# Broadcasting the first RMSNorm gain on chip: one-row load, PE spread into PSUM, renumbered gain waits

A Trainium2 kernel in raw Bass, reviewed for correctness before it was run.

## The reference

~~~python
import jax, jax.numpy as jnp
from jax import lax
import numpy as np
D_MODEL = 1024
BATCH = 1
SEQ = 512
DEPTH = 1
D_PLE = 256
D_MIX = 2 * D_MODEL
GM_WIDTH = D_MIX // 2
GM_HEADS = 8
GM_HEAD_DIM = GM_WIDTH // GM_HEADS
GM_CHUNK = 128
SSD_WIDTH = D_MIX - GM_WIDTH
SSD_HEAD_DIM = 64
SSD_HEADS = SSD_WIDTH // SSD_HEAD_DIM
SSD_GROUPS = 2
SSD_HEADS_PER_GROUP = SSD_HEADS // SSD_GROUPS
SSD_STATE = 128
SSD_CONV = 4
SSD_CHUNK = 128
D_FF = 4 * D_MODEL
EPS = 1e-6
GM_COLS = 2 * GM_WIDTH
SSD_CONV_CH = SSD_WIDTH + 2 * SSD_GROUPS * SSD_STATE
SSD_COLS = SSD_WIDTH + SSD_CONV_CH + SSD_HEADS
D_IN_PROJ = GM_COLS + SSD_COLS
kernel_name = "hybrid_gmlp_ssd_parallel_heads"
def rmsnorm(x, g):
    xf = x.astype(jnp.float32)
    y = xf * lax.rsqrt(jnp.mean(xf * xf, axis=-1, keepdims=True) + EPS)
    return (y * g.astype(jnp.float32)).astype(x.dtype)
def gmlp_chunk_mixer(uv, v_norm_g, ws, bs, out_norm_g):
    b, s, _ = uv.shape
    nc = s // GM_CHUNK
    uv = jax.nn.gelu(uv, approximate=False)
    u = uv[..., :GM_WIDTH].reshape(b, nc, GM_CHUNK, GM_HEADS, GM_HEAD_DIM)
    v = uv[..., GM_WIDTH:].reshape(b, s, GM_HEADS, GM_HEAD_DIM)
    v = rmsnorm(v, v_norm_g.reshape(GM_HEADS, GM_HEAD_DIM))
    v = v.reshape(b, nc, GM_CHUNK, GM_HEADS, GM_HEAD_DIM)
    causal = jnp.tril(jnp.ones((GM_CHUNK, GM_CHUNK), dtype=bool))
    w = jnp.where(causal[None], ws, jnp.zeros_like(ws))
    mixed = jnp.einsum('hts,bcshp->bcthp', w, v) + bs.T[None, None, :, :, None]
    y = (u * mixed).reshape(b, s, GM_WIDTH)
    return rmsnorm(y, out_norm_g)
def causal_depthwise_conv(x, w, bias):
    out = lax.conv_general_dilated(
        x, w[:, None, :], window_strides=(1,), padding=[(SSD_CONV - 1, 0)],
        dimension_numbers=('NWC', 'WIO', 'NWC'), feature_group_count=x.shape[-1])
    return out + bias
def ssd_chunked_scan(x, dt, A, B, C):
    b, s, G, R, P = x.shape
    N = B.shape[-1]
    nc, L = s // SSD_CHUNK, SSD_CHUNK
    x = x.reshape(b, nc, L, G, R, P)
    dt = dt.reshape(b, nc, L, G, R)
    B = B.reshape(b, nc, L, G, N)
    C = C.reshape(b, nc, L, G, N)
    cs = jnp.cumsum(dt * A, axis=2)
    x_dt = x * dt[..., None].astype(x.dtype)
    seg = cs[:, :, :, None] - cs[:, :, None, :]
    causal = jnp.tril(jnp.ones((L, L), dtype=bool))[:, :, None, None]
    lmat = jnp.exp(jnp.where(causal, seg, -jnp.inf)).astype(x.dtype)
    cb = jnp.einsum('bclgn,bcsgn->bclsg', C, B)
    y_diag = jnp.einsum('bclsgr,bcsgrp->bclgrp', cb[..., None] * lmat, x_dt)
    decay_states = jnp.exp(cs[:, :, -1:] - cs).astype(x.dtype)
    states = jnp.einsum('bclgn,bclgr,bclgrp->bcgrpn', B, decay_states, x_dt)
    chunk_decay = jnp.exp(cs[:, :, -1]).astype(x.dtype)
    def step(carry, inp):
        st, dec = inp
        return carry * dec[..., None, None] + st, carry
    init = jnp.zeros((b, G, R, P, N), dtype=states.dtype)
    _, prev = lax.scan(step, init, (jnp.moveaxis(states, 1, 0), jnp.moveaxis(chunk_decay, 1, 0)))
    prev = jnp.moveaxis(prev, 0, 1)
    y_off = jnp.einsum('bclgn,bcgrpn,bclgr->bclgrp', C, prev, jnp.exp(cs).astype(x.dtype))
    return (y_diag + y_off).reshape(b, s, G, R, P)
def ssd_mixer(zxbcdt, conv_w, conv_b, dt_bias, a_log, d_skip, norm_g):
    b, s, _ = zxbcdt.shape
    z = zxbcdt[..., :SSD_WIDTH]
    xbc = zxbcdt[..., SSD_WIDTH:SSD_WIDTH + SSD_CONV_CH]
    dt_raw = zxbcdt[..., SSD_WIDTH + SSD_CONV_CH:]
    xbc = jax.nn.silu(causal_depthwise_conv(xbc, conv_w, conv_b))
    xs = xbc[..., :SSD_WIDTH].reshape(b, s, SSD_GROUPS, SSD_HEADS_PER_GROUP, SSD_HEAD_DIM)
    Bm = xbc[..., SSD_WIDTH:SSD_WIDTH + SSD_GROUPS * SSD_STATE].reshape(b, s, SSD_GROUPS, SSD_STATE)
    Cm = xbc[..., SSD_WIDTH + SSD_GROUPS * SSD_STATE:].reshape(b, s, SSD_GROUPS, SSD_STATE)
    dt = jax.nn.softplus(dt_raw.astype(jnp.float32) + dt_bias.astype(jnp.float32))
    dt = dt.reshape(b, s, SSD_GROUPS, SSD_HEADS_PER_GROUP)
    A = -jnp.exp(a_log.astype(jnp.float32)).reshape(SSD_GROUPS, SSD_HEADS_PER_GROUP)
    y = ssd_chunked_scan(xs, dt, A, Bm, Cm)
    y = y + d_skip.reshape(SSD_GROUPS, SSD_HEADS_PER_GROUP)[:, :, None] * xs
    y = y.reshape(b, s, SSD_WIDTH) * jax.nn.silu(z)
    gw = SSD_WIDTH // SSD_GROUPS
    y = rmsnorm(y.reshape(b, s, SSD_GROUPS, gw), norm_g.reshape(SSD_GROUPS, gw))
    return y.reshape(b, s, SSD_WIDTH)
def setup_inputs(seed: int = 0) -> dict:
    key = jax.random.key(seed)
    ks = jax.random.split(key, 24)
    f32 = jnp.float32
    nrm = lambda k, shape, scale: jax.random.normal(k, shape, f32) * scale
    gain = lambda k, shape: 1.0 + 0.05 * jax.random.normal(k, shape, f32)
    dt_init = jnp.exp(jax.random.uniform(ks[14], (DEPTH, SSD_HEADS), f32,
                                         np.log(1e-3).astype(np.float32), np.log(1e-1).astype(np.float32)))
    return {
        "x": jax.random.normal(ks[0], (BATCH, SEQ, D_MODEL), f32),
        "p": jax.random.normal(ks[1], (DEPTH, BATCH, SEQ, D_PLE), f32),
        "norm_mix_g": gain(ks[2], (DEPTH, D_MODEL)),
        "w_in": nrm(ks[3], (DEPTH, D_MODEL, D_IN_PROJ), D_MODEL ** -0.5),
        "gm_v_norm_g": gain(ks[4], (DEPTH, GM_WIDTH)),
        "gm_ws": nrm(ks[5], (DEPTH, GM_HEADS, GM_CHUNK, GM_CHUNK), GM_CHUNK ** -0.5),
        "gm_bs": gain(ks[6], (DEPTH, GM_HEADS, GM_CHUNK)),
        "gm_out_norm_g": gain(ks[7], (DEPTH, GM_WIDTH)),
        "ssd_conv_w": nrm(ks[8], (DEPTH, SSD_CONV, SSD_CONV_CH), SSD_CONV ** -0.5),
        "ssd_conv_b": nrm(ks[9], (DEPTH, SSD_CONV_CH), 0.02),
        "ssd_dt_bias": dt_init + jnp.log(-jnp.expm1(-dt_init)),
        "ssd_a_log": jnp.log(jax.random.uniform(ks[10], (DEPTH, SSD_HEADS), f32, 1.0, 16.0)),
        "ssd_d": gain(ks[11], (DEPTH, SSD_HEADS)),
        "ssd_norm_g": gain(ks[12], (DEPTH, SSD_WIDTH)),
        "w_out": nrm(ks[13], (DEPTH, D_MIX, D_MODEL), D_MIX ** -0.5),
        "norm_mlp_g": gain(ks[15], (DEPTH, D_MODEL)),
        "w_ff1": nrm(ks[16], (DEPTH, D_MODEL, D_FF), D_MODEL ** -0.5),
        "w_ff2": nrm(ks[17], (DEPTH, D_FF, D_MODEL), D_FF ** -0.5),
        "ple_norm_g": gain(ks[18], (DEPTH, D_MODEL)),
        "w_ple_gate": nrm(ks[19], (DEPTH, D_MODEL, D_MODEL), D_MODEL ** -0.5),
        "w_ple_proj": nrm(ks[20], (DEPTH, D_PLE, D_MODEL), D_PLE ** -0.5),
        "final_norm_g": gain(ks[21], (D_MODEL,)),
    }
def reference(x, p, norm_mix_g, w_in, gm_v_norm_g, gm_ws, gm_bs, gm_out_norm_g,
              ssd_conv_w, ssd_conv_b, ssd_dt_bias, ssd_a_log, ssd_d, ssd_norm_g,
              w_out, norm_mlp_g, w_ff1, w_ff2, ple_norm_g, w_ple_gate, w_ple_proj,
              final_norm_g):
    h = x
    for i in range(DEPTH):
        proj = rmsnorm(h, norm_mix_g[i]) @ w_in[i]
        y_a = gmlp_chunk_mixer(proj[..., :GM_COLS], gm_v_norm_g[i], gm_ws[i], gm_bs[i],
                               gm_out_norm_g[i])
        y_b = ssd_mixer(proj[..., GM_COLS:], ssd_conv_w[i], ssd_conv_b[i], ssd_dt_bias[i],
                        ssd_a_log[i], ssd_d[i], ssd_norm_g[i])
        h = h + jnp.concatenate([y_a, y_b], axis=-1) @ w_out[i]
        hid = jax.nn.relu(rmsnorm(h, norm_mlp_g[i]) @ w_ff1[i])
        h = h + (hid * hid) @ w_ff2[i]
        gate = jax.nn.sigmoid(rmsnorm(h, ple_norm_g[i]) @ w_ple_gate[i])
        h = h + gate * (p[i] @ w_ple_proj[i])
    return rmsnorm(h, final_norm_g)
_drawn_inputs = setup_inputs
def setup_inputs(seed=0):
    import zlib
    import numpy as np
    out = dict(_drawn_inputs(seed))
    spreads = {}
    factors = {'gm_v_norm_g': 4.006, 'ssd_conv_b': 3.87, 'ple_norm_g': 25.791, 'gm_bs': 5.083}
    for name, (base, spread) in spreads.items():
        noise = np.random.default_rng([zlib.crc32(name.encode()), seed]).standard_normal(out[name].shape)
        drawn = base * np.exp(spread * noise) if base else spread * noise
        out[name] = __import__('jax').numpy.asarray(drawn.astype(out[name].dtype))
    for name, factor in factors.items():
        out[name] = (out[name] * factor).astype(out[name].dtype)
    return out
~~~

## The kernel before

This version passed the check below.

Parts that the change does not touch are left out, as marked.

~~~python
from contextlib import ExitStack
import concourse.bass as bass
from concourse import mybir
P = 128
F32 = mybir.dt.float32
F32R = mybir.dt.float32r
ALU = mybir.AluOpType
ACT = mybir.ActivationFunctionType
AX = mybir.AxisListType
V, X, BC, U, Z, OUT, PLE, GATE = 0, 2, 4, 5, 7, 9, 13, 14
EPS = 1e-6
WARM = 10
OUT_DVE = 640
TILES = (2, 3, 0, 1)
UNITS = 4
STEPS = 30
FORMS = 11
PRODUCTS = ("B11", "T3", "T2", "T1", "T4", "B21", "B22")
A_FORMS = ("A11", "S3", "S2", "S1", "A22", "A12", "S4")
QUARTER = {"T3": 0, "T1": 0, "B12": 0, "B11": 1, "T2": 1, "T4": 1, "B21": 2, "B22": 3}
SUMS = ("T3", "T2", "T1", "T4")
def build_layer(nc, a, out):
    _, SEQ, D = a["x"].shape
    NS = SEQ // P
    KT = D // P
    W = a["gm_v_norm_g"].shape[1]
    GH = a["gm_ws"].shape[1]
    R = a["ssd_a_log"].shape[1]
    G2 = 2
    RG = R // G2
    HD = W // R
    DF = a["w_ff1"].shape[2]
    NE = DF // 512
# ... lines 34 to 44 left out
    with ExitStack() as ctx:
        def sb(name, shape, dt=F32, where=ctx):
            return where.enter_context(nc.sbuf_tensor(name, shape, dt))
        def sem(name):
            return ctx.enter_context(nc.semaphore(name))
# ... lines 50 to 123 left out
        early_rms = sb("early_rms", [P, 1])
        rstd = sb("rstd", [P, 12])
        v_ssq = sb("v_ssq", [P, NS, GH])
        v_rms = sb("v_rms", [P, NS, GH])
# ... lines 128 to 131 left out
        acc = ctx.enter_context(nc.psum_tensor("acc", [P, 4, 512], F32))
        side = ctx.enter_context(nc.psum_tensor("side", [P, 4, 512], F32))
        cs_dram = nc.dram_tensor("cs_dram", [NS * R, P], F32, kind="Internal").ap()
        ple_dram = nc.dram_tensor("ple_dram", [NS, P, D], F32, kind="Internal").ap()
        w_landed = [sem(f"w_landed{i}") for i in range(4)]
        hi_ready = sem("hi_ready")
        lo_ready = sem("lo_ready")
        acc_full = sem("acc_full")
        act_evac = sem("act_evac")
        dve_evac = sem("dve_evac")
        side_full = [sem(f"side_full{i}") for i in range(4)]
        side_free = [sem(f"side_free{i}") for i in range(4)]
        x_landed = [sem(f"x_landed{i}") for i in range(NS)]
        gain_landed = [sem(f"gain_landed{i}") for i in range(2)]
        rows_landed, small_landed = sem("rows_landed"), sem("small_landed")
        ws_landed = sem("ws_landed")
        p_landed = sem("p_landed")
        ssq_ready, rms_ready = sem("ssq_ready"), sem("rms_ready")
        rstd_ready, xn_ready = sem("rstd_ready"), sem("xn_ready")
        xt_hi = sem("xt_hi")
        consts_ready = sem("consts_ready")
        eps_ready = sem("eps_ready")
        sqrt_loaded = sem("sqrt_loaded")
        dtb_zero = sem("dtb_zero")
        v_sq, v_sum = sem("v_sq"), sem("v_sum")
        v_rms_ready, v_rstd_ready = sem("v_rms_ready"), sem("v_rstd_ready")
        v_scaled, v_ready = sem("v_scaled"), sem("v_ready")
        conv_begun, silu_done = sem("conv_begun"), sem("silu_done")
        conv_step = sem("conv_step")
        wdt_zero, wdt_ready = sem("wdt_zero"), sem("wdt_ready")
        dt_step, dt_exp = sem("dt_step"), sem("dt_exp")
        ea_ready, dt_ready, dA_ready = sem("ea_ready"), sem("dt_ready"), sem("dA_ready")
        cs_ready, cs_stored = sem("cs_ready"), sem("cs_stored")
        seg_landed = [sem(f"seg_landed{i}") for i in range(2)]
        seg_step, seg_ready, xdt_ready, xsd_ready = sem("seg_step"), sem("seg_ready"), sem("xdt_ready"), sem("xsd_ready")
        exp_done, lm_ready = sem("exp_done"), sem("lm_ready")
        ssd_step = sem("ssd_step")
# ... lines 169 to 269 left out
        ADDS = ("T3 right", "T3 above", "T2", "T4", "B21", "B22")
        LAST_ADDS = ("B11 above", "B11 right", "T1 right", "T1 left", "C21", "C12")
        def add_count(u, what):
            return 2 + len(ADDS) * u + ADDS.index(what) + 1
        LO_COUNT = {"A11": 1, "S3": 2, "S2": 3, "S1": 4, "A22": 6, "A12": 6, "S4": 7}
        block = ctx.enter_context(nc.Block())
        @block.sync
        def _(sp):
            def piece(b, p, src, dst, shift=0):
                if not (isinstance(b, int) and b == 0):
                    sp.wait_ge(lo_ready, 4 * (b - 1) + p + 1 + shift)
                sp.dma_start(dst, src).then_inc(w_landed[p], 16)
            def load_k(b, w, c0, shift=0):
                for p in range(4):
                    piece(b, p, w[:, 2 * p:2 * p + 2, bass.ds(c0, 512)], w_raw[:, p], shift)
            def load_rows(b, w, k0, shift=0):
                for p in range(4):
                    piece(b, p, w[:, bass.ds(k0 + p, 1), :],
                          w_raw[:, p].rearrange("p a n -> p (a n)")[:, None, :], shift)
            def load_gain(g, slot):
                sp.dma_start(gain[:, slot, :], g.partition_broadcast(P)).then_inc(gain_landed[slot], 16)
            def load_x(s):
                sp.dma_start(h[:, s, :], x_dram[:, s, :]).then_inc(x_landed[s], 16)
            def first_piece(p):
                piece(0, p, w_in[:, 2 * p:2 * p + 2, W:W + 512], w_raw[:, p])
            load_x(0)
            load_gain(a["norm_mix_g"][0], 0)
            for p in range(3):
                first_piece(p)
            load_x(1)
            first_piece(3)
            load_x(2)
            load_x(3)
            load_k(V + 1, w_in, W + 512)
            cw = a["ssd_conv_w"][0].rearrange("k (i p) -> (k i) p", p=P)
            sp.dma_start(rows[0:48, :], cw).then_inc(rows_landed, 16)
            sp.dma_start(rows[48:60, :], a["ssd_conv_b"][0].rearrange("(i p) -> i p", p=P)).then_inc(rows_landed, 16)
            sp.dma_start(rows[60:68, :], a["gm_bs"][0]).then_inc(rows_landed, 16)
            sp.dma_start(y[:, 0:1, :].rearrange("p a (g s) -> p (a g) s", g=GH),
                         a["gm_ws"][0].rearrange("g t s -> t g s")).then_inc(ws_landed, 16)
            sp.dma_start(a_log[:], a["ssd_a_log"][0].partition_broadcast(P)).then_inc(small_landed, 16)
            sp.dma_start(d_skip[:], a["ssd_d"][0].partition_broadcast(P)).then_inc(small_landed, 16)
            sp.wait_ge(dtb_zero, 1)
            sp.dma_start(dt_b[0:R, :], a["ssd_dt_bias"][0].rearrange("(p o) -> p o", o=1)).then_inc(small_landed, 16)
            sp.dma_start(w_dt[:], w_in[:, :, 4 * W + 512:4 * W + 512 + R]).then_inc(small_landed, 16)
            load_gain(a["gm_v_norm_g"][0], 1)
            for i in range(3):
                load_k(X + i, w_in, 3 * W + 512 * i)
            sp.wait_ge(xn_ready, NS)
            load_gain(a["gm_out_norm_g"][0], 0)
            load_k(U, w_in, 0)
            sp.wait_ge(v_ready, NS)
            load_gain(a["ssd_norm_g"][0], 1)
            load_k(U + 1, w_in, 512)
            for i in range(2):
                load_k(Z + i, w_in, 2 * W + 512 * i)
            load_rows(OUT, w_out, 0)
            sp.wait_ge(ya_norm, NS)
            load_gain(a["norm_mlp_g"][0], 0)
            load_rows(OUT + 1, w_out, 4)
            for s in range(NS):
# ... lines 331 to 413 left out
        def _(pool):
            pool.memset(ident[:], 0.0).then_inc(consts_ready, 1)
            pool.memset(ones[:], 1.0).then_inc(consts_ready, 1)
            pool.wait_ge(consts_ready, 2)
            pool.affine_select(out=ident[:], in_=ident[:], compare_op=ALU.not_equal, fill=1.0, base=0,
                               pattern=[[-1, P]], channel_multiplier=1).then_inc(consts_ready, 1)
            pool.affine_select(out=upper[:], in_=ones[:], compare_op=ALU.is_ge, fill=0.0, base=0,
                               pattern=[[1, P]], channel_multiplier=-1).then_inc(consts_ready, 1)
            pool.affine_select(out=after[:], in_=ones[:], compare_op=ALU.is_ge, fill=0.0, base=-1,
                               pattern=[[-1, P]], channel_multiplier=1).then_inc(consts_ready, 1)
            pool.memset(dt_b[:], 0.0).then_inc(dtb_zero, 1)
            for t in (wdt_hl, wdt_h):
                pool.memset(t[:].bitcast(F32), 0.0).then_inc(wdt_zero, 1)
            for s in range(NS):
                pool.wait_ge(act_evac, 4 + s + 1)
                if s < 2:
                    pool.wait_ge(xn_ready, 3 + s)
                else:
                    pool.wait_ge(v_sum, s - 1)
                pool.tensor_tensor(tmp[:, 2 * (s % 2):2 * (s % 2) + 2, :].rearrange("p a n -> p (a n)"),
                                   h[:, s, :], h[:, s, :], ALU.mult).then_inc(v_sq, 1)
            for s in range(NS):
                if s == 0:
                    pool.wait_ge(gain_landed[1], 16)
                pool.wait_ge(v_scaled, s + 1)
                pool.tensor_tensor(h[:, s, :], h[:, s, :], gain[:, 1, :], ALU.mult).then_inc(v_ready, 1)
            pool.wait_ge(cs_ready, 1)
            for j in range(8):
                g, c = divmod(j, 4)
                heads = slice(g * RG, g * RG + RG)
                sg = seg[:, j % 2]
                pool.wait_ge(seg_landed[j % 2], 16 * (j // 2 + 1))
                pool.tensor_tensor(sg, sg, cs[:, c * R + g * RG:c * R + (g + 1) * RG][:, :, None].broadcast_to(
                    [P, RG, P]), ALU.subtract).then_inc(seg_step, 1)
                pool.wait_ge(seg_step, j + 1)
                pool.tensor_tensor(sg, sg, upper[:, None, :].broadcast_to([P, RG, P]), ALU.mult
                                   ).then_inc(seg_ready, 1)
                if j == 0:
                    for i in range(8):
# ... lines 453 to 460 left out
                pool.tensor_tensor(xdt_v, xs, dt[:, c, heads][:, :, None].broadcast_to([P, RG, HD]),
                                   ALU.mult).then_inc(xdt_ready, 1)
                pool.wait_ge(xdt_ready, 2 * j + 1)
                pool.tensor_tensor(xdd_v, xdt_v, decay[:, 1, c, heads][:, :, None].broadcast_to([P, RG, HD]),
                                   ALU.mult).then_inc(xdt_ready, 1)
                if j == 0:
                    pool.wait_ge(small_landed, 16 * 4)
                pool.tensor_tensor(xs, xs, d_skip[:, heads][:, :, None].broadcast_to([P, RG, HD]),
                                   ALU.mult).then_inc(xsd_ready, 1)
            def t_add(u, name, p):
                at = (slice(None), slice(2 * p, 2 * p + 2))
# ... lines 472 to 494 left out
        def _(act):
            def split_hi(b, p):
# ... lines 497 to 504 left out
                n = 1 if b == PLE else 2
                act.activation(w_hi[:, half, 2 * p:2 * p + n, :], w_raw[:, p, 0:n, :], ACT.Copy).then_inc(hi_ready, 1)
            def sums(n, s):
                i = 4 * n + s
# ... lines 509 to 530 left out
            def xt_evac(n, s):
                hi = a_hi if n == 0 else b_hi
                for q in range(2):
# ... lines 534 to 537 left out
                    act.activation(hi[:, 4 * q:4 * q + 4, c * P:c * P + P],
                                   bank.rearrange("p (k n) -> p k n", k=4), ACT.Copy).then_inc(xt_hi, 1)
            def yt_evac(part, s):
                bank = wait_full(act, ("yt", part, s))
# ... lines 542 to 547 left out
                act.activation(hi[:, 4 * q:4 * q + 4, s * P:s * P + P],
                               bank.rearrange("p (k n) -> p k n", k=4), ACT.Copy).then_inc(yt_hi, 1)
            def split_form(n, p):
                u, j = divmod(n, FORMS)
# ... lines 552 to 556 left out
                else:
# ... lines 558 to 563 left out
                    act.wait_ge(ff_step, form_end(n - 3))
                act.activation(hi[at], src, ACT.Copy).then_inc(form_hi, 1)
            def relu(u, i):
                n = 8 * u + i
# ... lines 568 to 570 left out
                else:
                    wait_filled(act, ("xt", 1, 2 + i, 1))
                act.activation(tmp[:, i % 2, :], acc[:, hid_bank(u, i), :], ACT.Relu).then_inc(relu_done, 1)
            def square(u, i):
                n = 8 * u + i
# ... lines 576 to 580 left out
                dst = a1[:, i, :] if i < 4 else a2[1][:, i - 4, :]
                act.activation(dst, tmp[:, i % 2, :], ACT.Square).then_inc(hid_raw, 1)
            def split_a(u, name):
                if name == "A11":
                    act.wait_ge(hid_raw, 8 * u + 4)
                    act.activation(a11_hi[:], a1[:, :, 0:256], ACT.Copy).then_inc(hid_hi, 1)
                elif name[0] == "A":
                    k = 0 if name == "A2a" else 2
                    act.wait_ge(hid_raw, 8 * u + 8)
                    act.activation(a2[0][:, k:k + 2, :], a2[1][:, k:k + 2, :], ACT.Copy).then_inc(hid_hi, 1)
                else:
                    act.wait_ge(s_raw, 7 * u + {"S3": 1, "S1": 5, "S2": 6, "S4": 7}[name])
# ... lines 593 to 595 left out
                    hi, raw, _ = s_form[int(name[1])]
                    act.activation(hi[:], raw[:], ACT.Copy).then_inc(hid_hi, 1)
            def exp_seg(j):
                if j:
                    wait_filled(act, ("diag", j - 1))
                act.wait_ge(seg_ready, j + 1)
                act.activation(lm[:], seg[:, j % 2], ACT.Exp).then_inc(exp_done, 1)
            def load_seg(j):
                g, c = divmod(j, 4)
                if j == 0:
                    act.wait_ge(cs_stored, 16)
                if j >= 2:
                    act.wait_ge(exp_done, j - 1)
                row = c * R + g * RG
                act.dma_start(seg[:, j % 2].rearrange("p r n -> p (r n)"),
                              cs_dram[row:row + RG, :].rearrange("r n -> (r n)").partition_broadcast(P)
                              ).then_inc(seg_landed[j % 2], 16)
            act.wait_ge(eps_ready, 1)
            act.activation(early_rms[:], eps[:], ACT.Sqrt).then_inc(sqrt_loaded, 1)
            sums(0, 0)
            split_hi(0, 0)
            xt_evac(0, 0)
            split_hi(0, 1)
            split_hi(0, 2)
            sums(0, 1)
            split_hi(0, 3)
            xt_evac(0, 1)
            sums(0, 2)
            sums(0, 3)
            seg_at = {18: 0, 19: 1}
            seg_at.update({17 + 2 * j: j for j in range(2, 8)})
            for t in range(4 * OUT):
                b, s = divmod(t, 4)
                if 1 <= t < 3:
                    xt_evac(0, t + 1)
                if t >= 22 and t % 2 == 0:
# ... lines 632 to 641 left out
                if 10 <= t < 18:
# ... lines 643 to 645 left out
                    ins = act.activation(y[:, :, (t - 10) * P:(t - 10) * P + P],
                                         bank.rearrange("p (c n) -> p c n", c=NS), ACT.Copy)
                    freed(ins, ("xs", t - 10))
                if t == 11:
# ... lines 650 to 701 left out
                if b < X:
                    if t < 4:
                        wait_filled(act, ("xt", 0, s, 1))
                    act.activation(h[:, s, 512 * b:512 * b + 512], acc[:, s, :], ACT.Gelu).then_inc(act_evac, 1)
                elif b < U:
                    i = t - 4 * X
# ... lines 708 to 718 left out
                    else:
                        dst = bcT[:, i - 8, :]
                    act.activation(dst, conv[:, i % 2, :], ACT.Silu, bias=cols[:, 48 + i:49 + i]).then_inc(silu_done, 1)
                elif b < Z:
                    i = t - 4 * U
                    if i < 4:
                        act.wait_ge(v_sum, NS)
                    else:
                        act.wait_ge(ya_mul, i - 3)
                    act.activation(tmp[:, s, :], acc[:, s, :], ACT.Gelu).then_inc(act_evac, 1)
                else:
                    i = t - 4 * Z
                    act.wait_ge(ya_mul, 5 + i) if i < 4 else act.wait_ge(yb_mul, i - 3)
                    act.activation(tmp[:, s, :], acc[:, s, :], ACT.Silu).then_inc(act_evac, 1)
            for i in range(4):
                act.wait_ge(yb_mul, 4 + i + 1)
# ... lines 735 to 742 left out
            for b in range(OUT, OUT + 4):
                for s in range(4):
# ... lines 745 to 752 left out
                    if t == 45:
                        for k in range(2):
                            bank = wait_full(act, ("pt", k))
                            act.activation(p_hi[:, k, :], bank, ACT.Copy).then_inc(pt_hi, 1)
                    if b == OUT + 3:
                        if s >= 2:
                            xt_evac(1, s - 2)
                        sums(1, s)
            for s in range(4):
# ... lines 762 to 770 left out
                act.activation(y[:, s, :].rearrange("p (a n) -> p a n", a=2), acc[:, i:i + 2, :],
                               ACT.Copy).then_inc(act_evac, 1)
                split_form(s // 2, s % 2)
            for u in range(UNITS):
# ... lines 775 to 819 left out
            for i in range(8):
# ... lines 821 to 829 left out
                if i >= 2:
                    act.wait_ge(gated, i - 1)
                act.activation(conv[:, i % 2, :], acc[:, (i + 2) % 4, :], ACT.Sigmoid).then_inc(gate_act, 1)
                if b:
                    act.wait_ge(sqrt_loaded, j + 1)
# ... lines 835 to 848 left out
                if i == 7:
                    act.wait_ge(f_rstd_ready, j + 1)
                    act.wait_ge(h_gain, i + 1)
                    act.activation(y[:, s, OUT_DVE:], y[:, s, OUT_DVE:], ACT.Copy, scale=f_rstd[:, j:j + 1]
                                   ).then_inc(out_act, 1)
        @block.vector
        def _(dve):
            def split_lo(b, p):
                half = b % 2 if b < GATE else 1 - b % 2
                dve.wait_ge(hi_ready, 4 * b + p + 1)
                n = 1 if b == PLE else 2
                dve.tensor_tensor(w_lo[:, half, 2 * p:2 * p + n, :], w_raw[:, p, 0:n, :],
                                  w_hi[:, half, 2 * p:2 * p + n, :].bitcast(F32), ALU.subtract).then_inc(lo_ready, 1)
            def normed(n, s):
                i = 4 * n + s
                dve.wait_ge(rms_ready, i + 1)
                dve.reciprocal(rstd[:, i:i + 1], rms[:, i:i + 1]).then_inc(rstd_ready, 1)
                dve.wait_ge(rstd_ready, i + 1)
                slot, use = ((0, 1), (0, 3), (1, 3))[n]
                c = s if n < 2 else TILES[s]
                if s == 0:
                    dve.wait_ge(gain_landed[slot], 16 * use)
                if n == 0:
                    dst = h[:, s, :]
                else:
                    dst = tmp[:, 2 * (s % 2):2 * (s % 2) + 2, :].rearrange("p a n -> p (a n)")
                dve.scalar_tensor_tensor(dst, h[:, c, :], rstd[:, i:i + 1], gain[:, slot, :], ALU.mult, ALU.mult
                                         ).then_inc(xn_ready, 1)
            def xt_evac(n, s):
                hi, lo = (a_hi, a_lo) if n == 0 else (b_hi, b_lo)
                c = s if n < 2 else TILES[s]
                for q in range(2):
                    name = ("xt", n, s, q)
                    bank = side[:, fills[name][0], :]
                    dve.wait_ge(xt_hi, 8 * n + 2 * s + q + 1)
                    at = (slice(None), slice(4 * q, 4 * q + 4), slice(c * P, c * P + P))
                    dve.tensor_tensor(lo[at], bank.rearrange("p (k n) -> p k n", k=4), hi[at].bitcast(F32),
                                      ALU.subtract).then_inc(side_free[fills[name][0]], 1)
            def yt_evac(part, s, n):
                name = ("yt", part, s)
                bank = side[:, fills[name][0], :]
                hi, lo = (a_hi, a_lo) if part < 2 else (b_hi, b_lo)
# ... lines 891 to 895 left out
            def add_group(b, s):
# ... lines 897 to 903 left out
                hs = h[:, s, :].rearrange("p (a n) -> p a n", a=2)
                dve.tensor_tensor(hs, hs, acc[:, i:i + 2, :], ALU.add).then_inc(dve_evac, 1)
            dve.memset(eps[:], EPS).then_inc(eps_ready, 1)
            normed(0, 0)
# ... lines 908 to 937 left out
            for t in range(4 * OUT):
# ... lines 939 to 986 left out
                if t >= 21 and t % 2 == 1:
# ... lines 988 to 994 left out
                    if c:
                        off = wait_full(dve, ("off", j))
                        ins = dve.tensor_tensor(
                            term.rearrange("p (r d) -> p r d", r=RG), off.rearrange("p (r d) -> p r d", r=RG),
                            decay[:, 0, c, heads][:, :, None].broadcast_to([P, RG, HD]), ALU.mult)
                        freed(ins, ("off", j))
                        wait_free(dve, ("off", j))
# ... lines 1002 to 1006 left out
                    if c < 3:
                        new = wait_full(dve, ("state", j))
                        if c:
                            cv = carry[:].rearrange("p (r d) -> p r d", r=RG)
                            ssd(dve.tensor_tensor(cv, cv, decay[:, 2, c, heads][:, :, None].broadcast_to([P, RG, HD]),
                                                  ALU.mult))
                            ins = dve.tensor_tensor(carry[:], new, carry[:], ALU.add)
                        else:
                            ins = dve.tensor_copy(carry[:], new)
                        freed(ins, ("state", j))
                        wait_free(dve, ("state", j))
                if t == 35:
                    yt_evac(0, 0, 0)
                    yt_evac(0, 1, 1)
                if t == 32:
                    dve.wait_ge(m_rms_ready, 1)
                    dve.reciprocal(m_rstd[:, 0:4], m_rms[:, 0:4]).then_inc(m_rstd_ready, 1)
                    dve.wait_ge(m_rstd_ready, 1)
                    dve.wait_ge(gain_landed[0], 32)
                    for i in range(NS):
                        dve.scalar_tensor_tensor(h[:, i, :], h[:, i, :], m_rstd[:, i:i + 1], gain[:, 0, :],
                                                 ALU.mult, ALU.mult).then_inc(ya_norm, 1)
                if t == 19:
                    mask_cb(0)
                if X <= b < U:
                    i = t - 4 * X
                    dve.wait_ge(conv_begun, i + 1)
                    for k in range(1, 4):
                        w = cols[:, 12 * (3 - k) + i:12 * (3 - k) + i + 1]
                        dst = conv[:, i % 2, k:SEQ]
                        ins = dve.scalar_tensor_tensor(dst, acc[:, s, 0:SEQ - k], w, dst, ALU.mult, ALU.add)
                        if k < 3:
                            ins.then_inc(conv_step, 1)
                            dve.wait_ge(conv_step, 2 * i + k)
                        else:
                            ins.then_inc(dve_evac, 1)
                    if t == 13:
                        dve.wait_ge(dt_exp, 1)
                        chain(dve.tensor_scalar(d[0], d[2], 2.0, None, ALU.add))
                        chain(dve.reciprocal(d[1], d[0]))
                        chain(dve.tensor_tensor(d[2], d[2], d[1], ALU.mult))
                        chain(dve.tensor_tensor(d[0], d[2], d[2], ALU.mult))
                        chain(dve.tensor_scalar(d[1], d[0], 1.0 / 17, None, ALU.mult))
                        for m in (15, 13, 11):
                            chain(dve.scalar_tensor_tensor(d[1], d[1], 1.0 / m, d[0], ALU.add, ALU.mult))
                    if t == 14:
                        for m in (9, 7, 5, 3):
                            chain(dve.scalar_tensor_tensor(d[1], d[1], 1.0 / m, d[0], ALU.add, ALU.mult))
                        chain(dve.scalar_tensor_tensor(d[1], d[1], 1.0, d[2], ALU.add, ALU.mult))
                        dtf = dt[:].rearrange("p c r -> p (c r)")
                        dve.scalar_tensor_tensor(dtf, d[1], 2.0, d[4], ALU.mult, ALU.add).then_inc(dt_ready, 1)
                        dve.wait_ge(dt_ready, 1)
                        dve.wait_ge(ea_ready, 1)
                        ea = e_a[:, None, :].broadcast_to([P, NS, R])
                        dve.scalar_tensor_tensor(dA[:], dt[:], -1.0, ea, ALU.mult, ALU.mult).then_inc(dA_ready, 1)
                    if 9 <= t < 13:
                        hv = h[:, t - 9, :].rearrange("p (g n) -> p g n", g=GH)
                        dve.tensor_tensor(hv, hv, v_rstd[:, t - 9, :][:, :, None].broadcast_to([P, GH, P]),
                                          ALU.mult).then_inc(v_scaled, 1)
                elif U <= b < Z:
                    i = t - 4 * U
                    dve.wait_ge(*emptied(b, s))
                    if i == 0 or i == 4:
                        for head in range(4 * (i // 4), 4 * (i // 4) + 4):
                            wait_free(dve, ("mix", head))
                    c0 = 512 * (b - U)
                    hv = h[:, s, c0:c0 + 512]
                    dve.tensor_tensor(hv, hv, tmp[:, s, :], ALU.mult).then_inc(ya_mul, 1)
                elif b >= Z:
                    g = b - Z
                    dve.wait_ge(*emptied(b, s))
                    wait_free(dve, ("diag", 4 * g + s))
                    yv = y[:, s, 512 * g:512 * g + 512]
                    dve.tensor_tensor(yv, yv, tmp[:, s, :], ALU.mult).then_inc(yb_mul, 1)
            def yb_scale(g):
                at = slice(4 + 4 * g, 8 + 4 * g)
                dve.wait_ge(m_rms_ready, 2 + g)
                dve.reciprocal(m_rstd[:, at], m_rms[:, at]).then_inc(m_rstd_ready, 1)
                dve.wait_ge(m_rstd_ready, 2 + g)
                dve.wait_ge(gain_landed[1], 32)
                for i in range(NS):
                    yv = y[:, i, 512 * g:512 * g + 512]
                    dve.scalar_tensor_tensor(yv, yv, m_rstd[:, 4 + 4 * g + i:5 + 4 * g + i],
                                             gain[:, 1, 512 * g:512 * g + 512], ALU.mult, ALU.mult).then_inc(yb_norm, 1)
            yt_evac(0, 2, 2)
            yt_evac(0, 3, 3)
            for b in range(OUT, OUT + 4):
                for s in range(4):
                    t = 4 * b + s
                    split_lo(b + 1, s)
                    if b == OUT and s < 2:
                        for i in (2 * s, 2 * s + 1):
                            yt_evac(1, i, 4 + i)
                    if 41 <= t < 45:
                        for q in range(2):
# ... lines 1102 to 1261 left out
            for i in range(8):
                j, b = 2 * (i // 4) + i % 2, i // 2 % 2
                s = TILES[j]
                if i < 2:
                    for p in (2 * i, 2 * i + 1):
                        split_lo(GATE + 1, p)
                if i == 2:
                    xt_evac(2, 2)
                    xt_evac(2, 3)
                at = slice(512 * b, 512 * b + 512)
                dve.wait_ge(gate_act, i + 1)
                dve.wait_ge(y_landed[s], 16)
                dve.tensor_tensor(y[:, s, at], y[:, s, at], conv[:, i % 2, :], ALU.mult).then_inc(gated, 1)
                dve.wait_ge(gated, i + 1)
                dve.tensor_tensor(h[:, s, at], h[:, s, at], y[:, s, at], ALU.add).then_inc(h_final, 1)
                dve.wait_ge(h_final, i + 1)
                if i == 0:
                    dve.wait_ge(gain_landed[0], 16 * 4)
                dve.tensor_tensor(y[:, s, at], h[:, s, at], gain[:, 0, at], ALU.mult).then_inc(h_gain, 1)
                if b:
                    dve.wait_ge(f_rms_ready, j + 1)
                    dve.reciprocal(f_rstd[:, j:j + 1], f_rms[:, j:j + 1]).then_inc(f_rstd_ready, 1)
                    dve.wait_ge(f_rstd_ready, j + 1)
                    dve.wait_ge(h_gain, i + 1)
                    end = OUT_DVE if i == 7 else D
                    dve.tensor_scalar(y[:, s, 0:end], y[:, s, 0:end], f_rstd[:, j:j + 1], None, ALU.mult
                                      ).then_inc(out_dve, 1)
        @block.tensor
        def _(pe):
            def banks_free(b, s):
                if b:
                    pe.wait_ge(*emptied(*last_user(b, s)))
            def split_ready(b, p):
                pe.wait_ge(lo_ready, 4 * b + p + 1)
            def product(dst, st, mv, start, stop):
                pe.matmul(dst, st[0], mv[0], start=start, stop=False)
                pe.matmul(dst, st[0], mv[1], start=False, stop=False)
                return pe.matmul(dst, st[1], mv[0], start=False, stop=stop)
            def group_rows(b, s, act_hl, between=None):
                banks_free(b, s)
                for k in range(KT):
# ... lines 1303 to 1308 left out
                    at = (slice(None), k, slice(s * P, s * P + P))
                    ins = product(acc[:, s, :], [t[at] for t in act_hl],
                                  [t[:, b % 2, k, :] for t in (w_hi, w_lo)], k == 0, k == KT - 1)
                ins.then_inc(acc_full, 1)
# ... lines 1313 to 1320 left out
            def group_pair(b, s, act_hl, k0, nk=4, between=None):
                banks_free(b, s)
                for n in range(2):
                    if between and n == 1:
                        between()
                    for k in range(nk):
                        if s == 0 and n == 0 and nk == 4:
                            split_ready(b, k)
                        elif s == 0 and nk == 2:
                            split_ready(b, 2 * k + n)
                        sub = 2 * k + n if nk == 4 else 2 * (2 * k + n)
                        at = (slice(None), k0 + k, slice(s * P, s * P + P))
                        ins = product(acc[:, 2 * (s % 2) + n, :], [t[at] for t in act_hl],
                                      [t[:, b % 2, sub, :] for t in (w_hi, w_lo)], k == 0, k == nk - 1)
                ins.then_inc(acc_full, 1)
# ... lines 1336 to 1341 left out
                ins.then_inc(side_full[fills[name][0]], 1)
            def turn(name, src):
                bank = open_bank(name)
                for i in range(4):
                    ins = pe.transpose(bank[:, i * P:i * P + P], src(i), ident[:])
                filled(ins, name)
            def turn_norm(n, s):
                pe.wait_ge(xn_ready, 4 * n + s + 1)
                if n == 2 and s == 0:
                    pe.wait_ge(h_last, len(LAST_ADDS))
                src = h[:, s, :] if n == 0 else tmp[:, 2 * (s % 2):2 * (s % 2) + 2, :].rearrange("p a n -> p (a n)")
                for q in range(2):
                    turn(("xt", n, s, q), lambda i: src[:, (4 * q + i) * P:(4 * q + i + 1) * P])
            A, B = (a_hi, a_lo), (b_hi, b_lo)
            pe.wait_ge(consts_ready, 3)
            for i in range(WARM):
                pe.matmul(acc[:, i % 2, 0:P], ident[:], ones[:], start=True, stop=True)
            turn_norm(0, 0)
            for i in range(WARM):
                pe.matmul(acc[:, i % 2, 0:P], ident[:], ones[:], start=True, stop=True)
            for t in range(4 * OUT):
                b, s = divmod(t, 4)
                if X <= b < U:
                    group_cols(b, s, A)
                else:
                    group_rows(b, s, A, (lambda: turn_norm(0, t + 1)) if t < NS - 1 else None)
                if t == 2:
                    pe.wait_ge(rows_landed, 16 * 3)
                    filled(pe.transpose(open_bank("cols")[:, 0:68], rows[0:68, :], ident[0:68, 0:68]), "cols")
                if t == 4:
                    pe.wait_ge(ws_landed, 16)
                    for i in range(2):
                        turn(("ws", i), lambda g: y[:, 0, (4 * i + g) * P:(4 * i + g + 1) * P])
                if 9 <= t < 17:
                    i = t - 9
                    pe.wait_ge(silu_done, i + 1)
# ... lines 1378 to 1385 left out
                if t == 11:
                    bank = open_bank("dt_nat")
                    wait_free(pe, "dt")
                    for c in range(NS):
                        ins = pe.transpose(bank[:, 2 * c * R:2 * (c + 1) * R], dtT[:, c * P:c * P + P],
                                           ident[0:2 * R, 0:2 * R])
                    filled(ins, "dt_nat")
                if t == 16:
                    pe.wait_ge(cs_ready, 1)
                    filled(pe.transpose(open_bank("csT")[0:NS * R, 0:P], cs[:], ident[:]), "csT")
                if 15 <= t < 19:
                    if t == 15:
# ... lines 1398 to 1559 left out
_INS = ["x", "p", "norm_mix_g", "w_in", "gm_v_norm_g", "gm_ws", "gm_bs", "gm_out_norm_g", "ssd_conv_w", "ssd_conv_b",
        "ssd_dt_bias", "ssd_a_log", "ssd_d", "ssd_norm_g", "w_out", "norm_mlp_g", "w_ff1", "w_ff2", "ple_norm_g",
        "w_ple_gate", "w_ple_proj", "final_norm_g"]
def kernel(**inputs):
# ... lines 1564 to 1568 left out
    for name in _INS:
        arr = np.ascontiguousarray(inputs[name])
        arrays[f"in_{name}"] = arr
        aps[name] = nc.dram_tensor(f"in_{name}", arr.shape, mybir.dt.from_np(arr.dtype), kind="ExternalInput").ap()
    shape = inputs["x"].shape
    out = nc.dram_tensor("out_0", shape, F32, kind="ExternalOutput").ap()
# ... lines 1575 to 1578 left out
~~~

## The change

The first norm's gain used to arrive as a 128-partition broadcast DMA that shared the queues with the first x and weight loads. It is now loaded as a single row, and the TensorEngine spreads it over the partitions with two K=1 matmuls against a row of ones into `acc` banks 2 and 3. The first row tile is normalised straight from PSUM to shorten the start. ScalarE copies the gain to SBUF for the other three tiles, and the gain semaphore thresholds and warm-up matmuls are adjusted to match.

~~~diff
--- before.py
+++ after.py
@@ -149,8 +149,9 @@
         ssq_ready, rms_ready = sem("ssq_ready"), sem("rms_ready")
         rstd_ready, xn_ready = sem("rstd_ready"), sem("xn_ready")
         xt_hi = sem("xt_hi")
         consts_ready = sem("consts_ready")
+        gain_spread, gain_copied = sem("gain_spread"), sem("gain_copied")
         eps_ready = sem("eps_ready")
         sqrt_loaded = sem("sqrt_loaded")
         dtb_zero = sem("dtb_zero")
         v_sq, v_sum = sem("v_sq"), sem("v_sum")
@@ -291,10 +292,10 @@
             def load_x(s):
                 sp.dma_start(h[:, s, :], x_dram[:, s, :]).then_inc(x_landed[s], 16)
             def first_piece(p):
                 piece(0, p, w_in[:, 2 * p:2 * p + 2, W:W + 512], w_raw[:, p])
+            sp.dma_start(gain[0:1, 1, :], a["norm_mix_g"]).then_inc(gain_landed[1], 16)
             load_x(0)
-            load_gain(a["norm_mix_g"][0], 0)
             for p in range(3):
                 first_piece(p)
             load_x(1)
             first_piece(3)
@@ -311,8 +312,9 @@
             sp.dma_start(d_skip[:], a["ssd_d"][0].partition_broadcast(P)).then_inc(small_landed, 16)
             sp.wait_ge(dtb_zero, 1)
             sp.dma_start(dt_b[0:R, :], a["ssd_dt_bias"][0].rearrange("(p o) -> p o", o=1)).then_inc(small_landed, 16)
             sp.dma_start(w_dt[:], w_in[:, :, 4 * W + 512:4 * W + 512 + R]).then_inc(small_landed, 16)
+            sp.wait_ge(gain_spread, 2)
             load_gain(a["gm_v_norm_g"][0], 1)
             for i in range(3):
                 load_k(X + i, w_in, 3 * W + 512 * i)
             sp.wait_ge(xn_ready, NS)
@@ -433,9 +435,9 @@
                 pool.tensor_tensor(tmp[:, 2 * (s % 2):2 * (s % 2) + 2, :].rearrange("p a n -> p (a n)"),
                                    h[:, s, :], h[:, s, :], ALU.mult).then_inc(v_sq, 1)
             for s in range(NS):
                 if s == 0:
-                    pool.wait_ge(gain_landed[1], 16)
+                    pool.wait_ge(gain_landed[1], 32)
                 pool.wait_ge(v_scaled, s + 1)
                 pool.tensor_tensor(h[:, s, :], h[:, s, :], gain[:, 1, :], ALU.mult).then_inc(v_ready, 1)
             pool.wait_ge(cs_ready, 1)
             for j in range(8):
@@ -612,8 +614,10 @@
                               ).then_inc(seg_landed[j % 2], 16)
             act.wait_ge(eps_ready, 1)
             act.activation(early_rms[:], eps[:], ACT.Sqrt).then_inc(sqrt_loaded, 1)
             sums(0, 0)
+            act.wait_ge(gain_spread, 2)
+            act.activation(gain[:, 0, :], acc[:, 2:4, :].rearrange("p a n -> p (a n)"), ACT.Copy).then_inc(gain_copied, 1)
             split_hi(0, 0)
             xt_evac(0, 0)
             split_hi(0, 1)
             split_hi(0, 2)
@@ -863,17 +867,23 @@
                 i = 4 * n + s
                 dve.wait_ge(rms_ready, i + 1)
                 dve.reciprocal(rstd[:, i:i + 1], rms[:, i:i + 1]).then_inc(rstd_ready, 1)
                 dve.wait_ge(rstd_ready, i + 1)
-                slot, use = ((0, 1), (0, 3), (1, 3))[n]
+                slot, use = ((0, 0), (0, 2), (1, 4))[n]
                 c = s if n < 2 else TILES[s]
-                if s == 0:
+                g = gain[:, slot, :]
+                if n == 0 and s == 0:
+                    dve.wait_ge(gain_spread, 2)
+                    g = acc[:, 2:4, :].rearrange("p a n -> p (a n)")
+                elif n == 0 and s == 1:
+                    dve.wait_ge(gain_copied, 1)
+                elif n and s == 0:
                     dve.wait_ge(gain_landed[slot], 16 * use)
                 if n == 0:
                     dst = h[:, s, :]
                 else:
                     dst = tmp[:, 2 * (s % 2):2 * (s % 2) + 2, :].rearrange("p a n -> p (a n)")
-                dve.scalar_tensor_tensor(dst, h[:, c, :], rstd[:, i:i + 1], gain[:, slot, :], ALU.mult, ALU.mult
+                dve.scalar_tensor_tensor(dst, h[:, c, :], rstd[:, i:i + 1], g, ALU.mult, ALU.mult
                                          ).then_inc(xn_ready, 1)
             def xt_evac(n, s):
                 hi, lo = (a_hi, a_lo) if n == 0 else (b_hi, b_lo)
                 c = s if n < 2 else TILES[s]
@@ -1021,9 +1031,9 @@
                 if t == 32:
                     dve.wait_ge(m_rms_ready, 1)
                     dve.reciprocal(m_rstd[:, 0:4], m_rms[:, 0:4]).then_inc(m_rstd_ready, 1)
                     dve.wait_ge(m_rstd_ready, 1)
-                    dve.wait_ge(gain_landed[0], 32)
+                    dve.wait_ge(gain_landed[0], 16)
                     for i in range(NS):
                         dve.scalar_tensor_tensor(h[:, i, :], h[:, i, :], m_rstd[:, i:i + 1], gain[:, 0, :],
                                                  ALU.mult, ALU.mult).then_inc(ya_norm, 1)
                 if t == 19:
@@ -1082,9 +1092,9 @@
                 at = slice(4 + 4 * g, 8 + 4 * g)
                 dve.wait_ge(m_rms_ready, 2 + g)
                 dve.reciprocal(m_rstd[:, at], m_rms[:, at]).then_inc(m_rstd_ready, 1)
                 dve.wait_ge(m_rstd_ready, 2 + g)
-                dve.wait_ge(gain_landed[1], 32)
+                dve.wait_ge(gain_landed[1], 48)
                 for i in range(NS):
                     yv = y[:, i, 512 * g:512 * g + 512]
                     dve.scalar_tensor_tensor(yv, yv, m_rstd[:, 4 + 4 * g + i:5 + 4 * g + i],
                                              gain[:, 1, 512 * g:512 * g + 512], ALU.mult, ALU.mult).then_inc(yb_norm, 1)
@@ -1275,9 +1285,9 @@
                 dve.wait_ge(gated, i + 1)
                 dve.tensor_tensor(h[:, s, at], h[:, s, at], y[:, s, at], ALU.add).then_inc(h_final, 1)
                 dve.wait_ge(h_final, i + 1)
                 if i == 0:
-                    dve.wait_ge(gain_landed[0], 16 * 4)
+                    dve.wait_ge(gain_landed[0], 16 * 3)
                 dve.tensor_tensor(y[:, s, at], h[:, s, at], gain[:, 0, at], ALU.mult).then_inc(h_gain, 1)
                 if b:
                     dve.wait_ge(f_rms_ready, j + 1)
                     dve.reciprocal(f_rstd[:, j:j + 1], f_rms[:, j:j + 1]).then_inc(f_rstd_ready, 1)
@@ -1353,13 +1363,20 @@
                 for q in range(2):
                     turn(("xt", n, s, q), lambda i: src[:, (4 * q + i) * P:(4 * q + i + 1) * P])
             A, B = (a_hi, a_lo), (b_hi, b_lo)
             pe.wait_ge(consts_ready, 3)
-            for i in range(WARM):
+            for i in range(4):
+                pe.matmul(acc[:, i % 2, 0:P], ident[:], ones[:], start=True, stop=True)
+            pe.wait_ge(gain_landed[1], 16)
+            for i in range(2):
+                pe.matmul(acc[:, 2 + i, :], ones[0:1, :], gain[0:1, 1, 512 * i:512 * i + 512], start=True, stop=True
+                          ).then_inc(gain_spread, 1)
+            for i in range(WARM - 4):
                 pe.matmul(acc[:, i % 2, 0:P], ident[:], ones[:], start=True, stop=True)
             turn_norm(0, 0)
-            for i in range(WARM):
+            for i in range(4):
                 pe.matmul(acc[:, i % 2, 0:P], ident[:], ones[:], start=True, stop=True)
+            pe.wait_ge(gain_copied, 1)
             for t in range(4 * OUT):
                 b, s = divmod(t, 4)
                 if X <= b < U:
                     group_cols(b, s, A)
~~~

## The check

The check is the build for the chip, then a run in the instruction-level simulator with its race detector on. The run must end, and the outputs must be finite and agree with the reference within bounds. The ways it can end:

A. it passes
B. a data race: two accesses to the same memory (SBUF, PSUM or DRAM) that nothing orders, a PSUM bank conflict among them
C. a semaphore race: a wait that different increments can meet, or an increment or clear that is not ordered with a wait and can change what the wait sees
D. deadlock or hang: instructions wait on each other for ever, whether the build finds the cycle, the simulator stops, or the run times out
E. NaN or inf turns up in an output or on the way
F. wrong values: finite, but they differ from the reference by more than the check allows
G. a read of memory that was never written or still holds another tile's data, or an access out of bounds
H. the build refuses the kernel: no space, an operand or instruction that the hardware rules do not allow, or a check of the builder such as low-precision accumulation
I. the chip stops the program with an error

## The review, before the run

**Least trusted place: two readers of `acc[:, 2:4, :]`.** PE writes banks 2 and 3, and each matmul increments `gain_spread`. Two engines then read both banks.
- ScalarE, after `sums(0, 0)`: `act.wait_ge(gain_spread, 2)`, then the Copy into `gain[:, 0, :]`.
- VectorE, in `normed(0, 0)`: `dve.wait_ge(rms_ready, 1)`, the reciprocal, `dve.wait_ge(gain_spread, 2)`, then `scalar_tensor_tensor` with `g = acc[:, 2:4, :]`.

Both waits have PE as their source, so they order each reader after the writes only. `rms_ready` orders the DVE after the Sqrt in `sums(0, 0)`, which precedes the Copy. `gain_copied` is waited on by the DVE only at `s == 1`. ScalarE does not wait for `xn_ready` before its Copy. No edge therefore joins the Copy and the multiply in either direction.

They also meet in time. The Copy can start as soon as the Sqrt has issued and the gain is spread. The DVE follows one [P,1] reciprocal later. Each instruction streams 1024 elements per partition, roughly a microsecond, over the same two banks and all four quadrants.

The Trainium skill's PSUM page counts this as a collision: any two different engines on one bank and quadrant, reads against reads included, with wrong data likely. The visible code before the change avoids the pattern. `xt_evac` on the DVE waits for `xt_hi` from ScalarE, and the convolution taps wait for `conv_begun`. If the detector judges PSUM by bank and engine, this pair is reported. If it needs one write in the pair, it passes.

**PE reuse of banks 2 and 3: safe.** Group t=2 is the first later writer. `turn_norm(0, 0)` waits for `xn_ready` 1 (the DVE read), and `pe.wait_ge(gain_copied, 1)` covers the Copy. The warm-up matmuls in between touch banks 0 and 1 only.

**`gain` slot 1: safe.** The row lands (16) and PE reads it after `pe.wait_ge(gain_landed[1], 16)`. `sp.wait_ge(gain_spread, 2)` holds the `gm_v_norm_g` load until both matmuls are done. That also prevents a later DMA from filling the count of 16.

**`gain` slot 0: safe.** ScalarE writes it; DVE tile 1 waits for `gain_copied`, and tiles 2 and 3 follow in order. The `gm_out_norm_g` load waits for `xn_ready` NS, hence after the Copy and all its readers.

**Counts: consistent.** Slot 1 receives row 16, gm_v 32, ssd 48, ple 64. The waits are 16 (PE), 32 (Pool), 48 (`yb_scale`) and 16·4 (`normed(2, 0)`). Slot 0 receives gm_out 16, mlp 32, final 48. The waits are 16 at t=32, 16·2 for `normed(1, 0)`, and 16·3 at the end. `load_gain(a["ssd_norm_g"][0], 1)` still follows `v_ready` NS, so the 32 cannot be met early.

**Deadlock: none found.** PE's spread needs only `consts_ready` 3 and the row, which is the first DMA that SP issues. ScalarE's new wait follows `sums(0, 0)` and needs only PE. PE's `gain_copied` wait needs a Copy that precedes every ScalarE wait on the main loop.

**Shapes and legality: safe.** The source is [1,1024] and so is `gain[0:1, 1, :]`. The stationary operand is [1,128], the moving operand [1,512], and each output fills one bank with `start=True`. Only partition 0 of the row is read, so no unwritten SBUF is touched. The DVE instruction has one PSUM tensor input. Reading two adjacent banks in one instruction is allowed.

**Numerics: safe.** Each output is a single product with 1.0 in fp32.

Chances: A 36, B 55, C 2, D 2, E 1, F 1, G 1, H 1, I 1.
Forecast: B

## The result

The version failed with a data race.

~~~text
PsumBankConflict: PSUM bank conflict (core 0): Activation READ(acc) and the earlier DVE READ(acc) both use PSUM bank 2, partitions 0-31, and nothing orders them: the earlier instruction is DVE instruction #3 and engine Activation is only synchronized with DVE instructions through #1. Two engines may not access one 2048-byte PSUM bank within the same 32-partition quadrant at the same time, reads included and whether or not their bytes overlap (here partitions 0-127 on DVE and 0-127 on Activation): the bank is one single-ported RAM per partition and the hardware does not arbitrate. On trn2 the NEFF runs to completion and NRT reports TRAINIUM_NC_ERROR_TYPE_PSUM_COLLISION (NRT_EXEC_COMPLETED_WITH_ERR, code 1004), a colliding read can return corrupted data and a colliding Activation or DVE write is mostly dropped; measured for every pairing of a PE write, an Activation read or write and a DVE read or write in one block, clean across quadrants and across banks. Order the two with a semaphore wait, or put them on different banks. (neuron-cc's scheduler fences such pairs, in a pass concourse does not run; Tile serializes the accesses to each PSUM bank.)
Prior Instruction I-1729 : DVE TensorScalarPtr wait:S[gain_spread]>=2 out=[dt.float32@h_set:[[4096, 128], [1, 1024]]] in=[dt.float32@h_set:[[4096, 128], [1, 1024]], dt.float32@rstd_set:[[12, 128], [1, 1]], dt.float32@acc_set+1024:[[2048, 128], [1, 1024]]] op0=AluOpType.mult reverse0=False op1=AluOpType.mult reverse1=False apply_transpose=False is_tensor_scalar_addr=False is_scalar_tensor_tensor=True is_tensor_tensor_scan=False negate_second_output=False  update:S[xn_ready]++1
Current Instruction I-579 : ACT Activation wait:S[gain_spread]>=2 out=[dt.float32@gain_set:[[2048, 128], [1, 1024]]] in=[dt.float32@acc_set+1024:[[2048, 128], [1, 1024]], 0, 1, 0] func=ActivationFunctionType.Copy  update:S[gain_copied]++1
~~~

## The repair

A later version passed the same check. Against the failing version:

~~~diff
--- before.py
+++ after.py
@@ -609,20 +609,18 @@
                 if j >= 2:
                     act.wait_ge(exp_done, j - 1)
                 row = c * R + g * RG
                 act.dma_start(seg[:, j % 2].rearrange("p r n -> p (r n)"),
                               cs_dram[row:row + RG, :].rearrange("r n -> (r n)").partition_broadcast(P)
                               ).then_inc(seg_landed[j % 2], 16)
             act.wait_ge(eps_ready, 1)
             act.activation(early_rms[:], eps[:], ACT.Sqrt).then_inc(sqrt_loaded, 1)
             sums(0, 0)
-            act.wait_ge(gain_spread, 2)
-            act.activation(gain[:, 0, :], acc[:, 2:4, :].rearrange("p a n -> p (a n)"), ACT.Copy).then_inc(gain_copied, 1)
             split_hi(0, 0)
             xt_evac(0, 0)
             split_hi(0, 1)
             split_hi(0, 2)
             sums(0, 1)
             split_hi(0, 3)
             xt_evac(0, 1)
             sums(0, 2)
             sums(0, 3)
@@ -864,31 +862,25 @@
                 dve.tensor_tensor(w_lo[:, half, 2 * p:2 * p + n, :], w_raw[:, p, 0:n, :],
                                   w_hi[:, half, 2 * p:2 * p + n, :].bitcast(F32), ALU.subtract).then_inc(lo_ready, 1)
             def normed(n, s):
                 i = 4 * n + s
                 dve.wait_ge(rms_ready, i + 1)
                 dve.reciprocal(rstd[:, i:i + 1], rms[:, i:i + 1]).then_inc(rstd_ready, 1)
                 dve.wait_ge(rstd_ready, i + 1)
                 slot, use = ((0, 0), (0, 2), (1, 4))[n]
                 c = s if n < 2 else TILES[s]
-                g = gain[:, slot, :]
-                if n == 0 and s == 0:
-                    dve.wait_ge(gain_spread, 2)
-                    g = acc[:, 2:4, :].rearrange("p a n -> p (a n)")
-                elif n == 0 and s == 1:
-                    dve.wait_ge(gain_copied, 1)
-                elif n and s == 0:
+                if n and s == 0:
                     dve.wait_ge(gain_landed[slot], 16 * use)
                 if n == 0:
                     dst = h[:, s, :]
                 else:
                     dst = tmp[:, 2 * (s % 2):2 * (s % 2) + 2, :].rearrange("p a n -> p (a n)")
-                dve.scalar_tensor_tensor(dst, h[:, c, :], rstd[:, i:i + 1], g, ALU.mult, ALU.mult
+                dve.scalar_tensor_tensor(dst, h[:, c, :], rstd[:, i:i + 1], gain[:, slot, :], ALU.mult, ALU.mult
                                          ).then_inc(xn_ready, 1)
             def xt_evac(n, s):
                 hi, lo = (a_hi, a_lo) if n == 0 else (b_hi, b_lo)
                 c = s if n < 2 else TILES[s]
                 for q in range(2):
                     name = ("xt", n, s, q)
                     bank = side[:, fills[name][0], :]
                     dve.wait_ge(xt_hi, 8 * n + 2 * s + q + 1)
                     at = (slice(None), slice(4 * q, 4 * q + 4), slice(c * P, c * P + P))
@@ -908,18 +900,21 @@
                 if b == OUT:
                     dve.wait_ge(x_landed[s], 32)
                 else:
                     prev = before[b] + s + 1 - 4
                     dve.wait_ge(dve_evac, prev)
                 i = 2 * (s % 2)
                 hs = h[:, s, :].rearrange("p (a n) -> p a n", a=2)
                 dve.tensor_tensor(hs, hs, acc[:, i:i + 2, :], ALU.add).then_inc(dve_evac, 1)
             dve.memset(eps[:], EPS).then_inc(eps_ready, 1)
+            dve.wait_ge(gain_spread, 2)
+            dve.tensor_copy(gain[:, 0, :], acc[:, 2:4, :].rearrange("p a n -> p (a n)")).then_inc(gain_copied, 1)
+            dve.wait_ge(gain_copied, 1)
             normed(0, 0)
             split_lo(0, 0)
             xt_evac(0, 0)
             split_lo(0, 1)
             split_lo(0, 2)
             normed(0, 1)
             split_lo(0, 3)
             xt_evac(0, 1)
             normed(0, 2)
~~~

## Which parts matter

Each of these was run through the same check:

- only the part of the repair at lines 618 to 619 (from `act.wait_ge(gain_spread, 2)`) of the failing version: deadlocked ("DeadlockException: Deadlock detected! / simulate(): machine quiescent with 19 timeline(s) still parked — deadlock: /   core 0 I-1742: parked on SemWait { wait: SyncWait { sync_type: semaphore, id: 134, ant_name: Some("gain_copied"), wait_mode: sem_ge_imm, wait_value: Some(1), wait_reg: None }, receive_overhead_ns: 7 }")
- only the part of the repair at lines 885 to 885 (from `dve.scalar_tensor_tensor(dst, h[:, c, :], rstd[:, i:i + 1], g, ALU.mul`) of the failing version: failed with a data race ("RaceCondition: Single-core race (core 0) / WRITE(gain) without proper synchronization with prior op READ(gain) which is DVE instruction #3, but this WRITE is only synchronized with DVE instructions through #1. / Prior Instruction I-1729 : DVE TensorScalarPtr wait:S[gain_spread]>=2 out=[dt.float32@h_set:[[4096, 128], [1, 1024]]] in=[dt.float32@h_set:[[4096, 128], [1, 1024]], dt.float32@rstd_set:[[12, 128], [1, 1]], dt.float32@gain_set:[[2048, 128], [1, 1024]]] op0=AluOpType.mult reverse0=False op1=AluOpType.mult reverse1=False apply_transpose=False is_ten")
- only the part of the repair at lines 917 to 917 (from `normed(0, 0)`) of the failing version: failed with a data race, as before
- the repair without its part at lines 618 to 619 (from `act.wait_ge(gain_spread, 2)`) of the failing version: failed with a data race, as before
- the repair without its part at lines 873 to 879 (from `g = gain[:, slot, :]`) of the failing version: passed the check
- the repair without its part at lines 917 to 917 (from `normed(0, 0)`) of the failing version: read memory that it had not written, or went out of bounds ("RuntimeError: Attempt to read data for sbuf tensor gain (id: 13) accessed memory that's uninitialized")

## Why

Two instructions on different engines read `acc[:, 2:4, :]`, PSUM banks 2 and 3, and nothing orders them. On ScalarE it is `act.activation(gain[:, 0, :], acc[:, 2:4, :]...)`, after `act.wait_ge(gain_spread, 2)`. On VectorE it is the `scalar_tensor_tensor` of `normed(0, 0)`, where `g = acc[:, 2:4, :]...` follows `dve.wait_ge(gain_spread, 2)`.

Both waits are met by PE's two matmuls. They place each reader after the writes and say nothing about the readers' order between themselves.

The message's numbers follow from code order. VectorE's instruction 1 is `dve.memset(eps[:], EPS)`. Instruction 2 is the reciprocal of `normed(0, 0)`, and instruction 3 is the multiply.

The one wait on VectorE that ScalarE's printed code shows by then is `act.wait_ge(eps_ready, 1)`. That is why it is "only synchronized with DVE instructions through #1". In the other direction, `rms_ready` comes before the Copy in ScalarE's order and so cannot cover it. VectorE waits on `gain_copied` only from `s == 1`, after the multiply of tile 0. The word "earlier" in the message is the simulator's order, not an order the code enforces.

The repair leaves one engine reading the spread gain from banks 2 and 3. It removes ScalarE's wait and Copy. VectorE now does `dve.tensor_copy(gain[:, 0, :], acc[:, 2:4, :]...)` before `normed(0, 0)`, waits on `gain_copied` itself, and every tile reads the gain from SBUF. PE's existing `pe.wait_ge(gain_copied, 1)` then protects the banks against the later groups. This cures the fault: the conflicting pair no longer exists.

The runs of parts sort the hunks as follows.

- Removing ScalarE's Copy is necessary to this repair. The repair without that part still fails with a data race; by the code, VectorE's new copy meets ScalarE's in the same banks. Alone, the removal deadlocks: nothing increments `gain_copied` any more, while VectorE at `s == 1` and PE before its main loop both wait for it. The message names one parked wait on `gain_copied`; it does not say which engine holds it.
- Adding VectorE's copy is necessary to this repair. Without it the multiply reads `gain` slot 0, which nobody has written, and the run stops on uninitialized SBUF. Alone it leaves two engines on the banks, and a race remains.
- Reading `gain[:, slot, :]` in the multiply is not sufficient. Alone it removes the PSUM read and exposes the same missing edge in SBUF: ScalarE's write of `gain` against VectorE instruction 3's read.
- Deleting the `g` selection and its waits is tidying. The repair without that part passed, since `g` is then unused and its waits are already met.

Two things are not settled. Removing ScalarE's Copy and adding VectorE's, while tile 0 still reads `acc`, was not run; one engine would then hold both reads. Nor was a single added `act.wait_ge(xn_ready, 1)` before ScalarE's Copy. By the code that would order the two reads, and it looks free of a cycle, since ScalarE's `sums(0, 0)`, which feeds VectorE, comes before it.

## On a chip

Yes, whenever the two reads overlap in time, which is likely because both wait on the same semaphore, VectorE's multiply is one [P, 1] reciprocal further behind `rms_ready`, and each streams 1024 elements per partition. The Trainium skill's PSUM page reports ScalarE reads against VectorE reads on one bank and quadrant raising `PSUM_COLLISION` on trn2 (status 1004), with mostly wrong data in the colliding reads; here that would be the first norm's gain. That this kernel's reads overlap on a chip is not run.

## The review in hindsight

The review was right, and the deciding step was this: "Both waits have PE as their source, so they order each reader after the writes only." It then checked both directions for a substitute edge and found that `rms_ready` precedes the Copy and that the DVE waits on `gain_copied` only at `s == 1`. The tool's message names the same pair and the same missing order.

Its one open doubt was "If it needs one write in the pair, it passes", which put 36 on A. That doubt concerned the checker rather than the code, and the message closes it with "reads included". The rule it cited from the PSUM page already counted reads against reads.

Its closed items are borne out as far as the runs go: the renumbered gain counts, the spread matmuls and the slot 1 handling are unchanged in the version that passed.

## What to carry to other kernels

When a change gives a PSUM bank a second reading engine, look for an edge between the two readers. Two waits on the producer's semaphore order each reader after the write and leave the readers unordered. Reads against reads count on one bank and quadrant, so either let one engine evacuate the bank and share the SBUF copy, with the readers of that copy waiting for it, or make one reader wait for the other. When the instruction that increments a semaphore is removed, move the increment to its replacement, or the remaining waits that need that increment hang.
